# A change to a kernel

A Trainium2 kernel in Tile. Each change is traced through the code before it is run; then its result is given, and at the end why.

## The inputs

From the reference program:

~~~python
D_MODEL = 2048
BATCH = 1
SEQ = 256
DEPTH = 1
D_MIX = D_MODEL
D_POOL = D_MIX // 2
POOL_WINDOWS = (2, 4, 8, 16)
N_POOL_GROUPS = len(POOL_WINDOWS)
POOL_GROUP_DIM = D_POOL // N_POOL_GROUPS
D_GLA = D_MIX - D_POOL
GLA_HEADS = 4
GLA_DV = D_GLA // GLA_HEADS
GLA_DK_TOTAL = D_GLA // 2
GLA_DK = GLA_DK_TOTAL // GLA_HEADS
GLA_GATE_RANK = 16
GATE_LOGIT_NORMALIZER = 16.0
CHUNK = 64
D_IN = D_POOL + 2 * GLA_DK_TOTAL + 2 * D_GLA + GLA_GATE_RANK
D_FF = 5632
EPS = 1e-6
DEPTH_2 = 2
HEAD_DIM = 128
N_HEADS_A = D_MODEL // HEAD_DIM
N_KV_A = 4
ROT_DIM = HEAD_DIM // 4
IDX_HEADS = 16
IDX_DIM = 64
IDX_ROT = IDX_DIM // 4
TOPK_MAX = 256
N_HEADS_B = D_MODEL // HEAD_DIM
N_KV_B = 4
BLOCK_Q = 128
PLE_DIM = 256
ROPE_THETA = 500000.0
LN_EPS = 1e-5
N_A_LAYERS = DEPTH_2 // 2
N_B_LAYERS = DEPTH_2 - N_A_LAYERS
ALPHA = (2.0 * DEPTH_2) ** 0.25
BETA = (8.0 * DEPTH_2) ** -0.25
WIDTH_A = N_HEADS_A * HEAD_DIM
KVW_A = N_KV_A * HEAD_DIM
WIDTH_B = N_HEADS_B * HEAD_DIM
def setup_inputs(seed=0):
    out = dict(first_inputs(seed))
    for name, value in second_inputs(seed + 1).items():
        if name != "x":
            out[name + "_2"] = value
    return out
def setup_inputs(seed=0):
    import zlib
    import numpy as np
    out = dict(_drawn_inputs(seed))
    spreads = {}
    factors = {'ffn1_norm': 6.188,
     'mix_norm': 3.862,
     'b_alpha': 8.0,
     'gla_norm': 8.0,
     'ffn2_norm': 8.0,
     'final_norm': 3.204}
    for name, (base, spread) in spreads.items():
        noise = np.random.default_rng([zlib.crc32(name.encode()), seed]).standard_normal(out[name].shape)
        drawn = base * np.exp(spread * noise) if base else spread * noise
        out[name] = __import__('jax').numpy.asarray(drawn.astype(out[name].dtype))
    for name, factor in factors.items():
        out[name] = (out[name] * factor).astype(out[name].dtype)
    return out
~~~

## The kernel

This version passes the check below. Parts that the changes do not touch are left out, as marked.

~~~python
import math
from contextlib import ExitStack
import numpy as np
import concourse.bass as bass
import concourse.tile as tile
from concourse import mybir
from concourse._compat import with_exitstack
F32 = mybir.dt.float32
F32R = mybir.dt.float32r
I32 = mybir.dt.int32
AF = mybir.ActivationFunctionType
OP = mybir.AluOpType
AX = mybir.AxisListType
P = 128
S = 256
TB = S // P
D = 2048
NB = D // 512
D_FF = 5632
D_POOL = 1024
GLA_DK = 128
GLA_DV = 256
WINDOWS = (2, 4, 8, 16)
EPS = 1e-6
LN_EPS = 1e-5
HD = 128
N_SEL = 64
ROPE_THETA = 500000.0
ALPHA = 4.0 ** 0.25
BIG = 3.0e38
NEG = -1.0e30
B_BUFS = 28
RAW_BUFS = 4
WH_BUFS = 4
WL_BUFS = 4
ST_BUFS = 8
G_BUFS = 5
WARM = 11
class Split:
    def __init__(self, h, l):
        self.h = h
        self.l = l
        self.done = [False] * TB
class Block:
    def __init__(self, ctx, tc):
        self.tc = tc
        self.nc = tc.nc
        self.pend = []
        self.consts = ctx.enter_context(tc.tile_pool(name="consts", bufs=1))
        self.big = ctx.enter_context(tc.tile_pool(name="big", bufs=B_BUFS))
        self.wp = ctx.enter_context(tc.tile_pool(name="wp", bufs=RAW_BUFS))
        self.stp = ctx.enter_context(tc.tile_pool(name="stp", bufs=ST_BUFS))
        self.gp = ctx.enter_context(tc.tile_pool(name="gp", bufs=G_BUFS))
        self.sm = ctx.enter_context(tc.tile_pool(name="sm", bufs=4))
        self.ps = ctx.enter_context(tc.tile_pool(name="ps", bufs=1, space=bass.MemoryType.PSUM))
    def b4(self, shape, name, dt=F32):
        return self.big.tile(shape, dt, name=name, tag="b4")
    def st(self, shape, name, dt=F32):
        return self.stp.tile(shape, dt, name=name, tag="st")
    def small(self, shape, name, dt=F32, bufs=4):
        return self.sm.tile(shape, dt, name=name, tag=name, bufs=bufs)
    def acc(self):
        return self.ps.tile([P, 512], F32, name="acc", tag="acc", bufs=4)
    def tp(self, shape):
        return self.ps.tile(shape, F32, name="tp", tag="tp", bufs=2)
    def at(self, shape):
        return self.ps.tile(shape, F32, name="at", tag="at", bufs=2)
    def later(self, n, fn, *args):
        self.pend.append([n, fn, args])
    def run_next(self):
        _, fn, args = self.pend.pop(0)
        fn(*args)
    def tick(self):
        due, rest = [], []
        for item in self.pend:
            item[0] -= 1
            (due if item[0] <= 0 else rest).append(item)
        self.pend = rest
        for _, fn, args in due:
            fn(*args)
    def until(self, cond):
        while not cond():
            self.run_next()
    def gain(self, row, nb, eng=None):
        t = self.gp.tile([P, 512], F32, name="gain", tag="gain")
        src = bass.AP(tensor=row.tensor, offset=row.offset + nb * 512, ap=[[0, P], [1, 512]])
        (eng or self.nc.gpsimd).dma_start(t, src)
        return t
    def gemm(self, lhs, kts, w, n0, nw, evac):
        nc = self.nc
        accs = [self.acc() for _ in range(TB)]
        n = len(kts)
        for c in range(0, n, 2):
            pair = kts[c:c + 2]
            m = len(pair)
            raw = self.wp.tile([P, 2, 512], F32, name="raw", tag="raw", bufs=RAW_BUFS)
            wh = self.wp.tile([P, 2, 512], F32R, name="wh", tag="wh", bufs=WH_BUFS)
            wl = self.wp.tile([P, 2, 512], F32R, name="wl", tag="wl", bufs=WL_BUFS)
            nc.sync.dma_start(raw[:, :m, :nw],
                              w[pair[0] * P:(pair[0] + m) * P, n0:n0 + nw].rearrange("(j p) n -> p j n", p=P))
            nc.scalar.activation(wh[:, :m, :nw], raw[:, :m, :nw], AF.Copy)
            nc.vector.tensor_sub(wl[:, :m, :nw], raw[:, :m, :nw], wh[:, :m, :nw].bitcast(F32))
            for j, kt in enumerate(pair):
                first = c + j == 0
                last = c + j == n - 1
                for tb in range(TB):
                    h, l = lhs(kt, tb)
                    o = accs[tb][:, :nw]
                    nc.tensor.matmul(o, h, wh[:, j, :nw], start=first, stop=False)
                    nc.tensor.matmul(o, h, wl[:, j, :nw], start=False, stop=False)
                    nc.tensor.matmul(o, l, wh[:, j, :nw], start=False, stop=last)
            self.tick()
        for tb in range(TB):
            evac(tb, accs[tb][:, :nw])
    def new_T(self, name):
        return Split(self.b4([P, 4, S], name + "h", F32R), self.b4([P, 4, S], name + "l", F32R))
    def lhs_of(self, tiles, base=0):
        def f(kt, tb):
            q = (kt - base) // 4
            self.until(lambda: q < len(tiles) and tiles[q] is not None and tiles[q].done[tb])
            t = tiles[q]
            i = (kt - base) % 4
            return t.h[:, i, tb * P:(tb + 1) * P], t.l[:, i, tb * P:(tb + 1) * P]
        return f
    def transpose4(self, nat, n=4):
        p = self.tp([P, n, P])
        for i in range(n):
            self.nc.tensor.transpose(p[:, i, :], nat[:, i * P:(i + 1) * P], self.ident)
        return p
    def to_T(self, nat, T, tb):
        nc = self.nc
        p = self.transpose4(nat)
        sl = slice(tb * P, (tb + 1) * P)
        nc.scalar.activation(T.h[:, :, sl], p, AF.Copy)
        nc.vector.tensor_sub(T.l[:, :, sl], p, T.h[:, :, sl].bitcast(F32))
        T.done[tb] = True
    def to_T32(self, nat, T, tb, n=4):
        p = self.transpose4(nat, n)
        self.nc.scalar.activation(T[:, :n, tb * P:(tb + 1) * P], p, AF.Copy)
    def rsqrt(self, out, src, scale, eps, n):
        nc = self.nc
        v = self.small([P, n], f"rsv{n}", bufs=2)
        t = self.small([P, n], f"rst{n}", I32, bufs=2)
        y = self.small([P, n], f"rsy{n}", bufs=2)
        a = self.small([P, n], f"rsa{n}", bufs=2)
        nc.vector.tensor_scalar(v, src, scale, eps, op0=OP.mult, op1=OP.add)
        nc.vector.tensor_scalar(t, v.bitcast(I32), 1, None, op0=OP.logical_shift_right)
        nc.vector.tensor_scalar(y.bitcast(I32), t, -1.0, float(0x5f3759df), op0=OP.mult, op1=OP.add)
        for i in range(3):
            nc.vector.tensor_mul(a, y, v)
            nc.vector.scalar_tensor_tensor(a, a, -0.5, y, op0=OP.mult, op1=OP.mult)
            nc.vector.scalar_tensor_tensor(out if i == 2 else y, a, 1.5, y, op0=OP.add, op1=OP.mult)
    def warm(self):
        nc = self.nc
        z = self.small([P, 512], "warm", mybir.dt.bfloat16, bufs=1)
        nc.vector.memset(z, 0.0)
        p = self.at([P, 512])
        for i in range(WARM):
            nc.tensor.matmul(p, z[:, :P], z, start=True, stop=True)
    def setup(self):
        nc = self.nc
        c = self.consts
        self.ident = c.tile([P, P], F32, name="ident")
        nc.gpsimd.memset(self.ident, 0.0)
        nc.gpsimd.affine_select(out=self.ident, in_=self.ident, compare_op=OP.not_equal, fill=1.0,
                                base=0, pattern=[[-1, P]], channel_multiplier=1)
    def setup_mix(self, w_alpha, b_alpha, gla_norm, pool_scale):
        nc = self.nc
        c = self.consts
        def blocks(name, val, keep):
            t = c.tile([P, P], F32, name=name)
            nc.gpsimd.memset(t, 0.0)
            for b in range(2):
                nc.gpsimd.memset(t[b * 64:(b + 1) * 64, b * 64:(b + 1) * 64], val)
            base, pat, cm = keep
            nc.gpsimd.affine_select(out=t, in_=t, compare_op=OP.is_ge, fill=0.0, base=base,
                                    pattern=[[pat, P]], channel_multiplier=cm)
            return t
        g = 1.0 / 16.0
        self.Lc = blocks("Lc", g, (0, 1, -1))
        self.Uc = blocks("Uc", g, (-1, -1, 1))
        mf = blocks("mf", 1.0, (0, 1, -1))
        self.mask = c.tile([P, P], I32, name="mask")
        nc.vector.tensor_copy(self.mask, mf)
        self.Cc = c.tile([P, 2], F32, name="Cc")
        nc.gpsimd.memset(self.Cc, 0.0)
        for b in range(2):
            nc.gpsimd.memset(self.Cc[b * 64:(b + 1) * 64, b:b + 1], g)
        self.waug = self.st([32, 512], "waug")
        nc.gpsimd.memset(self.waug, 0.0)
        nc.gpsimd.dma_start(self.waug[0:16, :], w_alpha)
        nc.gpsimd.dma_start(self.waug[16:17, :], b_alpha)
        self.gn = c.tile([P, GLA_DV], F32, name="gn")
        nc.gpsimd.dma_start(self.gn, bass.AP(tensor=gla_norm.tensor, offset=gla_norm.offset,
                                             ap=[[0, P], [1, GLA_DV]]))
        psn = self.small([32, P], "psn", bufs=1)
        nc.gpsimd.memset(psn, 0.0)
        nc.gpsimd.dma_start(psn[0:8, :], pool_scale.rearrange("o (a p) -> (o a) p", p=P))
        pp = self.tp([P, 32])
        nc.tensor.transpose(pp, psn, self.ident[0:32, 0:32])
        self.pscale = c.tile([P, 8], F32, name="pscale")
        nc.vector.tensor_copy(self.pscale, pp[:, 0:8])
        self.edge = c.tile([P, 16, 9], F32, name="edge")
# ... lines 204 to 206 left out
    def setup_rope(self, positions):
        nc = self.nc
        c = self.consts
        inv = c.tile([P, 16], F32, name="inv")
# ... lines 211 to 213 left out
        posi = c.tile([P, TB], I32, name="posi")
        nc.gpsimd.dma_start(posi, positions.rearrange("o (t p) -> p (o t)", p=P))
        posf = c.tile([P, TB], F32, name="posf")
        nc.vector.tensor_copy(posf, posi)
        ang = c.tile([P, TB, 16], F32, name="ang")
        for tb in range(TB):
            nc.vector.tensor_scalar(ang[:, tb, :], inv, posf[:, tb:tb + 1], None, op0=OP.mult)
        self.cos = c.tile([P, TB, 16], F32, name="cos")
        self.sin = c.tile([P, TB, 16], F32, name="sin")
# ... lines 223 to 261 left out
        def load(nb):
            t = self.b4([P, TB, 512], f"x{nb}")
            self.gt[nb] = self.gain(row, nb, nc.sync)
            nc.sync.dma_start(t, x[:, nb * 512:(nb + 1) * 512].rearrange("(t p) n -> p t n", p=P))
            self.x4.append(t)
        def part(nb):
            if nb + 1 < NB:
                load(nb + 1)
            for tb in range(TB):
                self.norm_part(nb, tb, now=True)
            if nb == NB - 1:
                self.norm_end()
        load(0)
        for nb in range(NB):
            self.later(1 << 30, part, nb)
        self.XT = self.XTn
    def norm_begin(self, row):
        self.ss = self.small([P, TB, NB], "ss", bufs=2)
        self.XTn = []
        self.grow = row
        self.gt = {}
        self.rstd = self.small([P, TB], "rstd", bufs=2)
    def norm_part(self, nb, tb, keep=False, now=False):
        nc = self.nc
        if tb == 0:
# ... lines 287 to 298 left out
    def norm_end(self):
        nc = self.nc
        s = self.small([P, TB], "ssum", bufs=2)
        nc.vector.tensor_reduce(s, self.ss, axis=AX.X, op=OP.add)
        self.rsqrt(self.rstd, s, 1.0 / D, EPS, TB)
    def norm_after(self, row, keep=False):
        def f(nb, tb):
            if nb == 0 and tb == 0:
                self.norm_begin(row)
            self.norm_part(nb, tb, keep)
            if nb == NB - 1 and tb == TB - 1:
                self.norm_end()
                self.XT = self.XTn
        return f
    def ffn(self, w_in, w_out, after):
        nc = self.nc
        XT = self.lhs_of(self.XT)
        rstd = self.rstd
        nblk = D_FF // 512
        half = (nblk + 1) // 2
        for part in range(2):
            b0 = part * half
            blks = list(range(b0, min(nblk, b0 + half)))
            HT = []
            for j in blks:
                s = self.b4([P, TB, 512], "silu")
                HTj = self.new_T("ht")
                HT.append(HTj)
                def ev_gate(tb, p):
                    nc.scalar.activation(s[:, tb, :], p, AF.Silu, scale=rstd[:, tb:tb + 1])
                def ev_up(tb, p):
                    nc.vector.scalar_tensor_tensor(s[:, tb, :], p, rstd[:, tb:tb + 1], s[:, tb, :],
                                                   op0=OP.mult, op1=OP.mult)
                    self.later(1, self.to_T, s[:, tb, :], HTj, tb)
                self.gemm(XT, list(range(16)), w_in, j * 512, 512, ev_gate)
                self.gemm(XT, list(range(16)), w_in, D_FF + j * 512, 512, ev_up)
            lhs = self.lhs_of(HT, base=b0 * 4)
            kts = list(range(b0 * 4, b0 * 4 + 4 * len(blks)))
            for nb in range(NB):
                def ev_out(tb, p):
                    x = self.x4[nb][:, tb, :]
                    nc.vector.scalar_tensor_tensor(x, p, 0.5, x, op0=OP.mult, op1=OP.add)
                    if part == 1:
                        after(nb, tb)
                self.gemm(lhs, kts, w_out, nb * 512, 512, ev_out)
    def mix(self, w_in, w_pool, w_out, after):
        nc = self.nc
        XT = self.lhs_of(self.XT)
        rstd = self.rstd
        K16 = list(range(16))
        rq = self.small([P, TB], "rq", bufs=1)
        nc.vector.tensor_scalar(rq, rstd, GLA_DK ** -0.5, None, op0=OP.mult)
        rn = self.small([P, TB, 32], "rn32", bufs=1)
        nc.gpsimd.memset(rn, 1.0)
        rT = self.small([32, S], "rT", bufs=1)
        la = self.b4([P, TB, 512], "la")
        EB = self.b4([P, TB, 512], "EB")
        EI = self.b4([P, TB, 512], "EI")
        ET = self.b4([P, TB, 512], "ET")
        gg = [self.b4([P, TB, 512], "gg") for _ in range(2)]
        dec = self.small([P, 4, 4], "dec", bufs=1)
        def gate_cols(tb, p, c0, n):
            c = c0
            while c < c0 + n:
                e = min(c0 + n, (c // 512 + 1) * 512)
                nc.scalar.activation(gg[c // 512][:, tb, c % 512:c % 512 + e - c], p[:, c - c0:e - c0], AF.Silu,
                                     scale=rstd[:, tb:tb + 1])
                c = e
        def r_trans(tb):
            q = self.tp([32, P])
            nc.tensor.transpose(q, rn[:, tb, :], self.ident)
            nc.vector.tensor_copy(rT[:, tb * P:(tb + 1) * P], q)
        def r_alpha(tb):
            z = self.at([P, 512])
            nc.tensor.matmul(z, rT[:, tb * P:(tb + 1) * P], self.waug, start=True, stop=True)
            ab = self.st([P, 512], "ab")
            nc.scalar.activation(ab, z, AF.Abs)
            nc.vector.tensor_scalar(la[:, tb, :], z, 0.0, None, op0=OP.min)
            nc.scalar.activation(ab, ab, AF.Exp, scale=-1.0)
            nc.scalar.activation(ab, ab, AF.Ln, bias=1.0)
            nc.vector.tensor_sub(la[:, tb, :], la[:, tb, :], ab)
        def r_cum(tb):
            bc = self.at([P, 512])
            nc.tensor.matmul(bc, self.Lc, la[:, tb, :], start=True, stop=True)
            nc.scalar.activation(EB[:, tb, :], bc, AF.Exp)
            nc.scalar.activation(EI[:, tb, :], bc, AF.Exp, scale=-1.0)
        def r_tail(tb):
            tl = self.at([P, 512])
            nc.tensor.matmul(tl, self.Uc, la[:, tb, :], start=True, stop=True)
            nc.scalar.activation(ET[:, tb, :], tl, AF.Exp)
        def r_dec():
            d = self.at([P, 4, 4])
            for h in range(4):
                for t in range(TB):
                    nc.tensor.matmul(d[:, h, 2 * t:2 * t + 2], la[:, t, h * P:(h + 1) * P], self.Cc,
                                     start=True, stop=True)
            nc.scalar.activation(dec, d, AF.Exp)
        def ev_r(tb, p):
            nc.vector.tensor_scalar(rn[:, tb, 0:16], p[:, 328:344], rstd[:, tb:tb + 1], None, op0=OP.mult)
            gate_cols(tb, p, 696, 328)
            self.later(1, r_trans, tb)
            self.later(2 + tb, r_alpha, tb)
            self.later(4 + tb, r_cum, tb)
            self.later(5 + tb, r_tail, tb)
            if tb == TB - 1:
                self.later(7, r_dec)
        self.gemm(XT, K16, w_in, 3768, 344, ev_r)
        kT = self.b4([P, 4, S], "kinvT")
        qT = self.b4([P, 4, S], "qdecT")
        scT = self.b4([P, TB, 4, P], "scT")
        nc.gpsimd.memset(scT, 0.0)
        vn = [self.b4([P, TB, 512], "vn") for _ in range(2)]
        def ev_k(tb, p):
            for t in (EI, ET):
                nc.vector.scalar_tensor_tensor(t[:, tb, :], p, rstd[:, tb:tb + 1], t[:, tb, :],
                                               op0=OP.mult, op1=OP.mult)
            self.later(1, self.to_T32, EI[:, tb, :], kT, tb)
        def sc_part(tb):
            sc = self.at([P, 4, P])
            sl = slice(tb * P, (tb + 1) * P)
            for h in range(4):
                nc.tensor.matmul(sc[:, h, :], kT[:, h, sl], qT[:, h, sl], start=True, stop=True)
            nc.vector.copy_predicated(scT[:, tb], self.mask[:, None, :].to_broadcast([P, 4, P]), sc)
        def ev_q(tb, p):
            nc.vector.scalar_tensor_tensor(EB[:, tb, :], p, rq[:, tb:tb + 1], EB[:, tb, :],
                                           op0=OP.mult, op1=OP.mult)
            self.later(1, self.to_T32, EB[:, tb, :], qT, tb)
            self.later(3 + tb, sc_part, tb)
        self.gemm(XT, K16, w_in, 1536, 512, ev_k)
        self.gemm(XT, K16, w_in, 1024, 512, ev_q)
        St = {}
        def kv_part(c, hp):
# ... lines 431 to 435 left out
            for e in range(2):
                h = 2 * hp + e
                nc.tensor.matmul(kv[:, e, :], ET[off:off + 64, tb, h * P:(h + 1) * P],
                                 vn[hp][off:off + 64, tb, e * GLA_DV:(e + 1) * GLA_DV], start=True, stop=True)
            if c == 0:
# ... lines 441 to 447 left out
            def ev_v(tb, p):
                nc.scalar.activation(vn[vb][:, tb, :], p, AF.Copy, scale=rstd[:, tb:tb + 1])
                if vb == 1 and tb == 1:
                    for c in range(3):
                        for hp in range(2):
                            self.later(1 + 2 * c + hp, kv_part, c, hp)
            self.gemm(XT, K16, w_in, 2048 + vb * 512, 512, ev_v)
        yT = [None, None, self.new_T("yt"), self.new_T("yt")]
        def gnorm(hp, tb):
            tv = gg[hp][:, tb, :].rearrange("p (a b) -> p a b", a=2)
            nc.vector.tensor_mul(tv, tv, self.gn[:, None, :].to_broadcast([P, 2, GLA_DV]))
# ... lines 459 to 486 left out
            def ev_g(tb, p):
                gate_cols(tb, p, g0, 348)
                if g0:
                    for hp in range(2):
                        self.later(1, gnorm, hp, tb)
                    self.later(2 + 3 * tb, o_part, tb)
            self.gemm(XT, K16, w_in, 3072 + g0, 348, ev_g)
        uT, wpt = {}, {}
        def window(pb, gi):
# ... lines 496 to 499 left out
            while sh < w:
                A = self.b4([P, 2, S], "win")
# ... lines 502 to 506 left out
            nc.vector.tensor_mul(prev[:, :, :w - 1], prev[:, :, :w - 1],
                                 ed[:, None, :].to_broadcast([P, 2, w - 1]))
            nc.vector.scalar_tensor_tensor(u2, prev, 1.0 / w, u2, op0=OP.mult, op1=OP.subtract)
        def pool_mm(pb, gi):
            T = yT[pb]
            for dt in range(2):
                yp = self.at([P, S])
                for ct in range(2):
                    nc.tensor.matmul(yp, wpt[pb][:, gi, ct, dt * P:(dt + 1) * P], uT[pb][:, 2 * gi + ct, :],
                                     start=ct == 0, stop=ct == 1)
                i = 2 * gi + dt
                pc = self.pscale[:, 4 * pb + i:4 * pb + i + 1]
                nc.scalar.activation(T.h[:, i, :], yp, AF.Copy, scale=pc)
                nc.vector.scalar_tensor_tensor(T.l[:, i, :], yp, pc, T.h[:, i, :].bitcast(F32),
                                               op0=OP.mult, op1=OP.subtract)
            if gi == 1:
                T.done = [True] * TB
        for pb in range(2):
            wpt[pb] = self.b4([P, 2, 2, 256], "wpt")
            nc.gpsimd.dma_start(wpt[pb], w_pool[2 * pb:2 * pb + 2].rearrange("g (c p) d -> p g c d", p=P))
            uT[pb] = self.b4([P, 4, S], "uT")
            yT[pb] = self.new_T("yt")
            def ev_p(tb, p):
                u = self.st([P, 512], "un")
                nc.scalar.activation(u, p, AF.Copy, scale=rstd[:, tb:tb + 1])
                self.later(1, self.to_T32, u, uT[pb], tb)
                self.later(2, window, pb, tb)
                self.later(4, pool_mm, pb, tb)
            self.gemm(XT, K16, w_in, pb * 512, 512, ev_p)
        order = list(range(8, 16)) + list(range(8))
        lhs = self.lhs_of(yT)
        for nb in range(NB):
            def ev_o(tb, p):
                x = self.x4[nb][:, tb, :]
                nc.vector.tensor_add(x, p, x)
                after(nb, tb)
            self.gemm(lhs, order, w_out, nb * 512, 512, ev_o)
    def out_proj(self, yT, w, scale, s_ap):
        nc = self.nc
        self.stats = self.small([P, TB, NB, 6], "stats", bufs=1)
        lhs = self.lhs_of(yT)
        for nb in range(NB):
            def ev(tb, p):
                x = self.x4[nb][:, tb, :]
                sc = scale if s_ap is None else s_ap[:, tb:tb + 1]
                nc.vector.scalar_tensor_tensor(x, x, sc, p, op0=OP.mult, op1=OP.add)
                nc.vector.bn_stats(self.stats[:, tb, nb, :], x)
            self.gemm(lhs, list(range(16)), w, nb * 512, 512, ev)
    def ln_ple(self, i, ln_g, ln_b, w_ple, w_gate, after):
        nc = self.nc
        mv = self.small([P, TB, 2], "mv", bufs=2)
        rs = self.small([P, TB], "lnrs", bufs=2)
        for tb in range(TB):
            nc.vector.bn_aggr(mv[:, tb, :], self.stats[:, tb])
        self.rsqrt(rs, mv[:, :, 1], 1.0, LN_EPS, TB)
        pp = [self.b4([P, TB, 512], "pp") for _ in range(NB)]
        def lhs(kt, tb):
            sl = slice(tb * P, (tb + 1) * P)
            return self.pT[i][:, kt, sl], self.pT[i][:, 2 + kt, sl]
        for nb in range(NB):
            def ev_pp(tb, a):
                nc.scalar.activation(pp[nb][:, tb, :], a, AF.Copy)
            self.gemm(lhs, [0, 1], w_ple, nb * 512, 512, ev_pp)
        XT = []
        def part(nb):
            g = self.gain(ln_g, nb)
            b = self.gain(ln_b, nb)
            T = self.new_T("xt")
            for tb in range(TB):
                x = self.x4[nb][:, tb, :]
                nc.vector.scalar_tensor_tensor(x, x, mv[:, tb, 0:1], g, op0=OP.subtract, op1=OP.mult)
                nc.vector.scalar_tensor_tensor(x, x, rs[:, tb:tb + 1], b, op0=OP.mult, op1=OP.add)
                self.to_T(x, T, tb)
            XT.append(T)
        self.until(lambda: not self.pend)
        for nb in range(NB):
            self.later(1 << 30, part, nb)
        lhs2 = self.lhs_of(XT)
        for nb in range(NB):
            def ev_gate(tb, a):
                x = self.x4[nb][:, tb, :]
                sg = self.st([P, 512], "sg")
                nc.scalar.activation(sg, a, AF.Sigmoid)
                nc.vector.tensor_mul(sg, sg, pp[nb][:, tb, :])
                nc.vector.tensor_add(x, x, sg)
                after(nb, tb)
            self.gemm(lhs2, list(range(16)), w_gate, nb * 512, 512, ev_gate)
    def load_p(self, i, p):
        nc = self.nc
        pn = self.st([P, TB, 256], "pn")
        nc.gpsimd.dma_start(pn, p.rearrange("(t p) n -> p t n", p=P))
        T = self.b4([P, 4, S], "pT", F32R)
        t = self.tp([P, TB, 2, P])
        for tb in range(TB):
            for j in range(2):
                nc.tensor.transpose(t[:, tb, j, :], pn[:, tb, j * P:(j + 1) * P], self.ident)
        for tb in range(TB):
            sl = slice(tb * P, (tb + 1) * P)
            nc.scalar.activation(T[:, 0:2, sl], t[:, tb], AF.Copy)
            nc.vector.tensor_sub(T[:, 2:4, sl], t[:, tb], T[:, 0:2, sl].bitcast(F32))
        self.pT[i] = T
    def mixer_a(self, w_in):
        nc = self.nc
        XT = self.lhs_of(self.XT)
        rstd = self.rstd
        K16 = list(range(16))
        ikT = self.small([P, 2, S], "ikT", bufs=1)
        nc.gpsimd.memset(ikT, 0.0)
        iw = self.small([P, TB, 16], "iw", bufs=1)
        groups = ((2, 5888, 336, 4), (0, 5120, 384, 6), (1, 5504, 384, 6))
        iqT = {}
        def ik_trans(t, tb):
            q = self.tp([P, P])
            nc.tensor.transpose(q, t, self.ident)
            for e in range(2):
                rows = slice(64 * e, 64 * e + 64)
                nc.vector.tensor_copy(ikT[rows, e, tb * P:(tb + 1) * P], q[rows, :])
# ... lines 624 to 658 left out
        for gi, n0, nw, heads in groups:
# ... lines 660 to 683 left out
        def ev_k(tb, p):
            t = self.st([P, 512], "kn")
            nc.scalar.activation(t, p, AF.Copy, scale=rstd[:, tb:tb + 1])
            self.rope(t, tb, 4, HD, 16)
            self.later(2, self.to_T32, t, kT, tb)
        def ev_v(tb, p):
            nc.scalar.activation(vn[:, tb, :], p, AF.Copy, scale=rstd[:, tb:tb + 1])
# ... lines 691 to 712 left out
        def ptrans(n, qb, sb, ctx):
            t = self.tp([P, 4, P])
            for h in range(4):
                nc.tensor.transpose(t[:, h, :], ctx["P", qb][:, h, sb * P:(sb + 1) * P], self.ident)
            pt = ctx["PT", qb, sb] = self.st([P, 4, P], "PT")
            nc.scalar.activation(pt, t, AF.Copy)
        def attend(n, qb, ctx):
            o = self.at([P, 4, HD])
            for h in range(4):
                for sb in range(qb + 1):
                    nc.tensor.matmul(o[:, h, :], ctx["PT", qb, sb][:, h, :], vn[:, sb, n * HD:(n + 1) * HD],
                                     start=sb == 0, stop=sb == qb)
            y = self.st([P, 512], "ya")
            for h in range(4):
                sl = slice(h * HD, (h + 1) * HD)
                nc.vector.scalar_tensor_tensor(y[:, sl], o[:, h, :], ctx["rc", qb][:, h:h + 1],
                                               ctx["gate"][:, qb, sl], op0=OP.mult, op1=OP.mult)
            self.later(1, self.to_T, y, yT[n], qb)
        def q_block(n, ctx):
            ctx["q"] = self.b4([P, 4, S], "qT")
            def ev(tb, p):
                t = self.st([P, 512], "qn")
                nc.scalar.activation(t, p, AF.Copy, scale=rstd[:, tb:tb + 1])
                self.rope(t, tb, 4, HD, 16)
                self.later(2, self.to_T32, t, ctx["q"], tb)
                if tb == TB - 1:
                    self.later(3, score, n, 0, ctx)
                    self.later(4, score, n, 1, ctx)
                    self.later(6, ptrans, n, 0, 0, ctx)
                    self.later(7, ptrans, n, 1, 0, ctx)
                    self.later(8, ptrans, n, 1, 1, ctx)
                    if n < 3:
                        self.later(9, attend, n, 0, ctx)
                        self.later(10, attend, n, 1, ctx)
            self.gemm(XT, K16, w_in, 512 * n, 512, ev)
        def gate_block(n, ctx):
            g = ctx["gate"] = self.b4([P, TB, 512], "gate")
            def ev(tb, p):
                nc.scalar.activation(g[:, tb, :], p, AF.Silu, scale=rstd[:, tb:tb + 1])
                if n == 3:
                    self.later(1 + tb, attend, n, tb, ctx)
            self.gemm(XT, K16, w_in, 3072 + 512 * n, 512, ev)
        return self.grouped(q_block, gate_block, yT)
    def grouped(self, q_block, gate_block, yT):
        for n in range(4):
            ctx = {}
            yT.append(self.new_T("yt"))
            for f in ((gate_block, q_block) if n < 3 else (q_block, gate_block)):
                f(n, ctx)
        return yT
    def mixer_b(self, w_kv, w_in):
        nc = self.nc
        c = self.consts
        Mn = c.tile([P, P], F32, name="Mn")
        nc.gpsimd.memset(Mn, -1.0)
        nc.gpsimd.affine_select(out=Mn, in_=Mn, compare_op=OP.is_ge, fill=0.0, base=0, pattern=[[-1, P]],
                                channel_multiplier=1)
        On = c.tile([P, P], F32, name="On")
        nc.gpsimd.memset(On, -1.0)
        XT = self.lhs_of(self.XT)
        K16 = list(range(16))
        kT = self.b4([P, 4, S], "kT")
        vn = self.b4([P, TB, 512], "vn")
        yT = []
        def ev_k(tb, p):
            t = self.st([P, 512], "kn")
            nc.scalar.activation(t, p, AF.Copy)
            self.later(1, self.to_T32, t, kT, tb)
        def ev_v(tb, p):
            nc.scalar.activation(vn[:, tb, :], p, AF.Copy)
        self.gemm(XT, K16, w_kv, 0, 512, ev_k)
        self.gemm(XT, K16, w_kv, 512, 512, ev_v)
        def strict(t):
            nc.gpsimd.affine_select(out=t, in_=t, compare_op=OP.is_gt, fill=0.0, base=0,
                                    pattern=[[0, 4], [1, P]], channel_multiplier=-1)
        def z_part(n, qb, sb, ctx):
            z = ctx["z", qb, sb] = self.at([P, 4, P])
            nc.tensor.matmul(z, kT[:, n, sb * P:(sb + 1) * P], ctx["q"][:, :, qb * P:(qb + 1) * P],
                             start=True, stop=True)
            sp = ctx["sp", qb, sb] = self.st([P, 4, P], "sp")
            nc.scalar.activation(sp, z, AF.Abs)
            nc.scalar.activation(sp, sp, AF.Exp, scale=-1.0)
            nc.scalar.activation(sp, sp, AF.Ln, bias=1.0)
            nc.vector.scalar_tensor_tensor(sp, z, 0.0, sp, op0=OP.max, op1=OP.add)
            if sb == qb:
                strict(sp)
        def a_part(n, qb, sb, ctx):
            z = ctx["z", qb, sb]
            nc.tensor.matmul(z, Mn, ctx["sp", qb, sb], start=False, stop=sb == qb, skip_group_check=True)
            for s2 in range(sb + 1, qb + 1):
                nc.tensor.matmul(z, On, ctx["sp", qb, s2], start=False, stop=s2 == qb, skip_group_check=True)
            a = ctx["a", qb, sb] = self.st([P, 4, P], "aT")
            nc.scalar.activation(a, z, AF.Exp)
            if sb == qb:
                strict(a)
        def attend(n, qb, ctx):
            o = self.at([P, 4, HD])
            for h in range(4):
                for sb in range(qb + 1):
                    nc.tensor.matmul(o[:, h, :], ctx["a", qb, sb][:, h, :], vn[:, sb, n * HD:(n + 1) * HD],
                                     start=sb == 0, stop=sb == qb)
            y = self.st([P, 512], "ya")
            nc.vector.tensor_mul(y, o.rearrange("p h d -> p (h d)"), ctx["gate"][:, qb, :])
            self.later(1, self.to_T, y, yT[n], qb)
        def q_block(n, ctx):
            ctx["q"] = self.b4([P, 4, S], "qT")
            def ev(tb, p):
                t = self.st([P, 512], "qn")
                nc.scalar.activation(t, p, AF.Copy, scale=HD ** -0.5)
                self.later(1, self.to_T32, t, ctx["q"], tb)
                if tb == TB - 1:
                    self.later(2, z_part, n, 0, 0, ctx)
                    self.later(3, z_part, n, 1, 1, ctx)
                    self.later(4, a_part, n, 0, 0, ctx)
                    self.later(5, z_part, n, 1, 0, ctx)
                    self.later(6, a_part, n, 1, 1, ctx)
                    self.later(7, a_part, n, 1, 0, ctx)
                    if n < 3:
                        self.later(8, attend, n, 0, ctx)
                        self.later(9, attend, n, 1, ctx)
            self.gemm(XT, K16, w_in, 512 * n, 512, ev)
        def gate_block(n, ctx):
            g = ctx["gate"] = self.b4([P, TB, 512], "gate")
            def ev(tb, p):
                nc.scalar.activation(g[:, tb, :], p, AF.Silu)
                if n == 3:
                    self.later(1 + tb, attend, n, tb, ctx)
            self.gemm(XT, K16, w_in, 2048 + 512 * n, 512, ev)
        return self.grouped(q_block, gate_block, yT)
@with_exitstack
def two_block_kernel(ctx, tc, a, out):
    nc = tc.nc
    k = Block(ctx, tc)
    k.warm()
    k.setup()
    k.first_norm(a["x"][0], a["ffn1_norm"])
# ... lines 849 to 851 left out
    k.ffn(a["ffn2_w_in"][0], a["ffn2_w_out"][0],
          k.norm_after(bass.AP(tensor=a["final_norm"].tensor, offset=a["final_norm"].offset, ap=[[D, 1], [1, D]]),
                       keep=True))
    k.setup_rope(a["positions_2"])
    k.pT = {}
    yT = k.mixer_a(a["w_in_a_2"][0])
    ra = k.small([P, TB], "ralpha", bufs=1)
    nc.vector.tensor_scalar(ra, k.rstd, ALPHA, None, op0=OP.mult)
    k.load_p(0, a["p_2"][0, 0])
    k.out_proj(yT, a["w_o_a_2"][0], None, ra)
    XTn = []
    def to_next(nb, tb):
        if tb == 0:
            XTn.append(k.new_T("xt"))
        k.later(1, k.to_T, k.x4[nb][:, tb, :], XTn[nb], tb)
    k.ln_ple(0, a["ln_g_2"][0:1], a["ln_b_2"][0:1], a["w_ple_2"][0], a["w_ple_gate_2"][0], to_next)
    k.XT = XTn
    yT = k.mixer_b(a["w_kv_b_2"], a["w_in_b_2"][0])
    k.load_p(1, a["p_2"][1, 0])
    k.out_proj(yT, a["w_o_b_2"][0], ALPHA, None)
    def to_out(nb, tb):
        nc.sync.dma_start(out[0, tb * P:(tb + 1) * P, nb * 512:(nb + 1) * 512], k.x4[nb][:, tb, :])
    k.ln_ple(1, a["ln_g_2"][1:2], a["ln_b_2"][1:2], a["w_ple_2"][1], a["w_ple_gate_2"][1], to_out)
_INS = ['x', 'ffn1_norm', 'ffn1_w_in', 'ffn1_w_out', 'mix_norm', 'w_in_mix', 'w_pool', 'pool_scale', 'w_alpha',
# ... lines 876 to 878 left out
_OUTS = [((1, S, D), 'float32')]
def kernel(**inputs):
# ... lines 881 to 887 left out
    for name in _INS:
        a = _np.ascontiguousarray(inputs[name])
        arrays[f"in_{name}_dram"] = a
        args[name] = nc.dram_tensor(f"in_{name}_dram", a.shape, _mybir.dt.from_np(a.dtype), kind="ExternalInput").ap()
    outs = []
    for i, (shape, dtype) in enumerate(_OUTS):
        dt = _mybir.dt.from_np(_np.dtype(dtype))
        outs.append(nc.dram_tensor(f"out_{i}_dram", shape, dt, kind="ExternalOutput").ap())
# ... lines 896 to 900 left out
~~~

## The check

Each version is built for the chip and then run in the instruction-level simulator with its race detector on. The run must end, and the outputs must be finite and agree with the reference within bounds. A version can fail by a data race, a semaphore race, a deadlock, NaN or inf, wrong values, a read of memory that it has not written, or a refusal by the build. The simulator fills memory that was never written with NaN and refuses most reads of bytes that still belong to an earlier tile. Tile gives a tile its slot at its first write; tiles of one tag take their slots in the order in which the code first writes them, while other ready work may be reordered; a deadlock over slots is found when the kernel is built.

## Change 1, to the kernel above

~~~diff
--- before.py
+++ after.py
@@ -34,7 +34,7 @@
 WH_BUFS = 4
 WL_BUFS = 4
 ST_BUFS = 8
-G_BUFS = 5
+G_BUFS = 4
 WARM = 11
 class Split:
     def __init__(self, h, l):
@@ -87,31 +87,35 @@
         (eng or self.nc.gpsimd).dma_start(t, src)
         return t
     def gemm(self, lhs, kts, w, n0, nw, evac):
-        nc = self.nc
-        accs = [self.acc() for _ in range(TB)]
+        self.gemms(lhs, kts, [(w, n0, nw, evac)])
+    def gemms(self, lhs, kts, blocks):
+        nc = self.nc
+        accs = [[self.acc() for _ in range(TB)] for _ in blocks]
         n = len(kts)
         for c in range(0, n, 2):
             pair = kts[c:c + 2]
             m = len(pair)
-            raw = self.wp.tile([P, 2, 512], F32, name="raw", tag="raw", bufs=RAW_BUFS)
-            wh = self.wp.tile([P, 2, 512], F32R, name="wh", tag="wh", bufs=WH_BUFS)
-            wl = self.wp.tile([P, 2, 512], F32R, name="wl", tag="wl", bufs=WL_BUFS)
-            nc.sync.dma_start(raw[:, :m, :nw],
-                              w[pair[0] * P:(pair[0] + m) * P, n0:n0 + nw].rearrange("(j p) n -> p j n", p=P))
-            nc.scalar.activation(wh[:, :m, :nw], raw[:, :m, :nw], AF.Copy)
-            nc.vector.tensor_sub(wl[:, :m, :nw], raw[:, :m, :nw], wh[:, :m, :nw].bitcast(F32))
-            for j, kt in enumerate(pair):
-                first = c + j == 0
-                last = c + j == n - 1
-                for tb in range(TB):
-                    h, l = lhs(kt, tb)
-                    o = accs[tb][:, :nw]
-                    nc.tensor.matmul(o, h, wh[:, j, :nw], start=first, stop=False)
-                    nc.tensor.matmul(o, h, wl[:, j, :nw], start=False, stop=False)
-                    nc.tensor.matmul(o, l, wh[:, j, :nw], start=False, stop=last)
-            self.tick()
-        for tb in range(TB):
-            evac(tb, accs[tb][:, :nw])
+            for (w, n0, nw, evac), acc in zip(blocks, accs):
+                raw = self.wp.tile([P, 2, 512], F32, name="raw", tag="raw", bufs=RAW_BUFS)
+                wh = self.wp.tile([P, 2, 512], F32R, name="wh", tag="wh", bufs=WH_BUFS)
+                wl = self.wp.tile([P, 2, 512], F32R, name="wl", tag="wl", bufs=WL_BUFS)
+                nc.sync.dma_start(raw[:, :m, :nw],
+                                  w[pair[0] * P:(pair[0] + m) * P, n0:n0 + nw].rearrange("(j p) n -> p j n", p=P))
+                nc.scalar.activation(wh[:, :m, :nw], raw[:, :m, :nw], AF.Copy)
+                nc.vector.tensor_sub(wl[:, :m, :nw], raw[:, :m, :nw], wh[:, :m, :nw].bitcast(F32))
+                for j, kt in enumerate(pair):
+                    first = c + j == 0
+                    last = c + j == n - 1
+                    for tb in range(TB):
+                        h, l = lhs(kt, tb)
+                        o = acc[tb][:, :nw]
+                        nc.tensor.matmul(o, h, wh[:, j, :nw], start=first, stop=False)
+                        nc.tensor.matmul(o, h, wl[:, j, :nw], start=False, stop=False)
+                        nc.tensor.matmul(o, l, wh[:, j, :nw], start=False, stop=last)
+                self.tick()
+                if c + 2 >= n:
+                    for tb in range(TB):
+                        evac(tb, acc[tb][:, :nw])
     def new_T(self, name):
         return Split(self.b4([P, 4, S], name + "h", F32R), self.b4([P, 4, S], name + "l", F32R))
     def lhs_of(self, tiles, base=0):
@@ -140,16 +144,8 @@
     def rsqrt(self, out, src, scale, eps, n):
         nc = self.nc
         v = self.small([P, n], f"rsv{n}", bufs=2)
-        t = self.small([P, n], f"rst{n}", I32, bufs=2)
-        y = self.small([P, n], f"rsy{n}", bufs=2)
-        a = self.small([P, n], f"rsa{n}", bufs=2)
-        nc.vector.tensor_scalar(v, src, scale, eps, op0=OP.mult, op1=OP.add)
-        nc.vector.tensor_scalar(t, v.bitcast(I32), 1, None, op0=OP.logical_shift_right)
-        nc.vector.tensor_scalar(y.bitcast(I32), t, -1.0, float(0x5f3759df), op0=OP.mult, op1=OP.add)
-        for i in range(3):
-            nc.vector.tensor_mul(a, y, v)
-            nc.vector.scalar_tensor_tensor(a, a, -0.5, y, op0=OP.mult, op1=OP.mult)
-            nc.vector.scalar_tensor_tensor(out if i == 2 else y, a, 1.5, y, op0=OP.add, op1=OP.mult)
+        nc.gpsimd.tensor_scalar(v, src, scale, eps, op0=OP.mult, op1=OP.add)
+        nc.gpsimd.tensor_tensor(out, v, self.mhalf[:, :n], op=OP.pow)
     def warm(self):
         nc = self.nc
         z = self.small([P, 512], "warm", mybir.dt.bfloat16, bufs=1)
@@ -160,6 +156,8 @@
     def setup(self):
         nc = self.nc
         c = self.consts
+        self.mhalf = c.tile([P, 4], F32, name="mhalf")
+        nc.gpsimd.memset(self.mhalf, -0.5)
         self.ident = c.tile([P, P], F32, name="ident")
         nc.gpsimd.memset(self.ident, 0.0)
         nc.gpsimd.affine_select(out=self.ident, in_=self.ident, compare_op=OP.not_equal, fill=1.0,
@@ -330,8 +328,12 @@
                     nc.vector.scalar_tensor_tensor(s[:, tb, :], p, rstd[:, tb:tb + 1], s[:, tb, :],
                                                    op0=OP.mult, op1=OP.mult)
                     self.later(1, self.to_T, s[:, tb, :], HTj, tb)
-                self.gemm(XT, list(range(16)), w_in, j * 512, 512, ev_gate)
-                self.gemm(XT, list(range(16)), w_in, D_FF + j * 512, 512, ev_up)
+                pair = [(w_in, j * 512, 512, ev_gate), (w_in, D_FF + j * 512, 512, ev_up)]
+                if j == 0:
+                    self.gemms(XT, list(range(16)), pair)
+                else:
+                    for b in pair:
+                        self.gemms(XT, list(range(16)), [b])
             lhs = self.lhs_of(HT, base=b0 * 4)
             kts = list(range(b0 * 4, b0 * 4 + 4 * len(blks)))
             for nb in range(NB):
@@ -398,10 +400,10 @@
             gate_cols(tb, p, 696, 328)
             self.later(1, r_trans, tb)
             self.later(2 + tb, r_alpha, tb)
-            self.later(4 + tb, r_cum, tb)
-            self.later(5 + tb, r_tail, tb)
+            self.later(5 + tb, r_cum, tb)
+            self.later(6 + tb, r_tail, tb)
             if tb == TB - 1:
-                self.later(7, r_dec)
+                self.later(8, r_dec)
         self.gemm(XT, K16, w_in, 3768, 344, ev_r)
         kT = self.b4([P, 4, S], "kinvT")
         qT = self.b4([P, 4, S], "qdecT")
@@ -531,7 +533,7 @@
                 nc.scalar.activation(u, p, AF.Copy, scale=rstd[:, tb:tb + 1])
                 self.later(1, self.to_T32, u, uT[pb], tb)
                 self.later(2, window, pb, tb)
-                self.later(4, pool_mm, pb, tb)
+                self.later(5, pool_mm, pb, tb)
             self.gemm(XT, K16, w_in, pb * 512, 512, ev_p)
         order = list(range(8, 16)) + list(range(8))
         lhs = self.lhs_of(yT)
@@ -578,22 +580,25 @@
                 nc.vector.scalar_tensor_tensor(x, x, rs[:, tb:tb + 1], b, op0=OP.mult, op1=OP.add)
                 self.to_T(x, T, tb)
             XT.append(T)
-        self.until(lambda: not self.pend)
+        assert not self.pend
         for nb in range(NB):
             self.later(1 << 30, part, nb)
         lhs2 = self.lhs_of(XT)
+        evs = []
         for nb in range(NB):
-            def ev_gate(tb, a):
+            def ev_gate(tb, a, nb=nb):
                 x = self.x4[nb][:, tb, :]
                 sg = self.st([P, 512], "sg")
                 nc.scalar.activation(sg, a, AF.Sigmoid)
                 nc.vector.tensor_mul(sg, sg, pp[nb][:, tb, :])
                 nc.vector.tensor_add(x, x, sg)
                 after(nb, tb)
-            self.gemm(lhs2, list(range(16)), w_gate, nb * 512, 512, ev_gate)
+            evs.append((w_gate, nb * 512, 512, ev_gate))
+        for blocks in (evs[0:2], evs[2:3], evs[3:4]):
+            self.gemms(lhs2, list(range(16)), blocks)
     def load_p(self, i, p):
         nc = self.nc
-        pn = self.st([P, TB, 256], "pn")
+        pn = self.small([P, TB, 256], "pn", bufs=1)
         nc.gpsimd.dma_start(pn, p.rearrange("(t p) n -> p t n", p=P))
         T = self.b4([P, 4, S], "pT", F32R)
         t = self.tp([P, TB, 2, P])
@@ -741,24 +746,21 @@
                     self.later(6, ptrans, n, 0, 0, ctx)
                     self.later(7, ptrans, n, 1, 0, ctx)
                     self.later(8, ptrans, n, 1, 1, ctx)
-                    if n < 3:
-                        self.later(9, attend, n, 0, ctx)
-                        self.later(10, attend, n, 1, ctx)
+                    self.later(9, attend, n, 0, ctx)
+                    self.later(10, attend, n, 1, ctx)
             self.gemm(XT, K16, w_in, 512 * n, 512, ev)
         def gate_block(n, ctx):
             g = ctx["gate"] = self.b4([P, TB, 512], "gate")
             def ev(tb, p):
                 nc.scalar.activation(g[:, tb, :], p, AF.Silu, scale=rstd[:, tb:tb + 1])
-                if n == 3:
-                    self.later(1 + tb, attend, n, tb, ctx)
             self.gemm(XT, K16, w_in, 3072 + 512 * n, 512, ev)
         return self.grouped(q_block, gate_block, yT)
     def grouped(self, q_block, gate_block, yT):
         for n in range(4):
             ctx = {}
             yT.append(self.new_T("yt"))
-            for f in ((gate_block, q_block) if n < 3 else (q_block, gate_block)):
-                f(n, ctx)
+            q_block(n, ctx)
+            gate_block(n, ctx)
         return yT
     def mixer_b(self, w_kv, w_in):
         nc = self.nc
@@ -823,20 +825,17 @@
                 if tb == TB - 1:
                     self.later(2, z_part, n, 0, 0, ctx)
                     self.later(3, z_part, n, 1, 1, ctx)
-                    self.later(4, a_part, n, 0, 0, ctx)
-                    self.later(5, z_part, n, 1, 0, ctx)
-                    self.later(6, a_part, n, 1, 1, ctx)
-                    self.later(7, a_part, n, 1, 0, ctx)
-                    if n < 3:
-                        self.later(8, attend, n, 0, ctx)
-                        self.later(9, attend, n, 1, ctx)
+                    self.later(5, a_part, n, 0, 0, ctx)
+                    self.later(7, z_part, n, 1, 0, ctx)
+                    self.later(8, a_part, n, 1, 1, ctx)
+                    self.later(10, a_part, n, 1, 0, ctx)
+                    self.later(11, attend, n, 0, ctx)
+                    self.later(12, attend, n, 1, ctx)
             self.gemm(XT, K16, w_in, 512 * n, 512, ev)
         def gate_block(n, ctx):
             g = ctx["gate"] = self.b4([P, TB, 512], "gate")
             def ev(tb, p):
                 nc.scalar.activation(g[:, tb, :], p, AF.Silu)
-                if n == 3:
-                    self.later(1 + tb, attend, n, tb, ctx)
             self.gemm(XT, K16, w_in, 2048 + 512 * n, 512, ev)
         return self.grouped(q_block, gate_block, yT)
 @with_exitstack
~~~

### Trace

1. The diff, hunk by hunk.
 - `G_BUFS` 5 to 4: tag `gain`, 2 KiB per slot.
 - `gemm` becomes `gemms` over a list of blocks: tags `acc`, `raw`, `wh`, `wl`, one `tick` per block and pair.
 - `rsqrt`: the Newton steps on VectorE become two GpSimd instructions; tags `rst`, `rsy`, `rsa` go; new const `mhalf` [P, 4].
 - `ffn`: gate and up of `j == 0` run as one pair.
 - `mix`: `r_cum`, `r_tail`, `r_dec`, `pool_mm` one tick later.
 - `ln_ple`: an assert for the drain; the first two gate blocks paired; `nb=nb` bound.
 - `load_p`: `pn` moves from `st` to its own tag, one slot.
 - `mixer_a`, `grouped`, `mixer_b`: q before gate for every n; attends always queued from q; delays in `mixer_b` changed.

2. Gains: can four slots block? In `ln_ple`, `part` takes `g` and `b` and reads both before the next part, so the fifth gain follows the reads of the first. In `first_norm`, `load(nb + 1)` precedes `norm_part(nb)`, so two are live. A norm has NB = 4 gains in all. Part of `norm_part` is left out; the printed order shows no cycle.

3. `gemms` with two blocks. First writes of `acc`: block 0 tb 0, tb 1, then block 1 tb 0, tb 1: four slots for `bufs=4`. PSUM is 4 + 2 + 2 = 8 banks, as the specification of 8 banks allows. Could the pair wait on itself? Every earlier evacuation is emitted before the pair's first matmul and reads only finished accumulators. Block 0 evacuates at c = 14 after its own `stop=last`; block 1 then finishes pair 14 in other banks. The Trainium skill, PSUM page, says that `first_mm` clears bits of its own bank only, so interleaved groups in four banks do not clear each other. `first` is c + j == 0 for each block: right.

4. Weights under the pair: each block's `raw`, `wh`, `wl` are written and read within its turn; four slots each rotate, with releases always earlier in the code. `zip` rebinds `evac` per block and calls it in the same turn, so no late binding.

5. `ffn`, j = 0: `s` is written by `ev_gate` after block 0's pair 14, and `ev_up` reads it after block 1's. Is `rstd` ready? In `first_norm`, `norm_end` runs in part 3, forced by `until` at kt 12, before either evacuation; elsewhere it runs in the preceding evacuation. The order of first writes in `b4` (s, then HT) is unchanged.

6. `rsqrt`. `mhalf` is filled in `setup`, before `first_norm`. Visible callers pass n = TB = 2 with sources `s` and `mv[:, :, 1]`, both SBUF, so the GpSimd ban on PSUM is not met. The width 4 serves n up to 4; a call in the left-out `o_part` cannot be checked. Values are a variance or mean square plus eps, positive, so power -0.5 is finite. The Trainium skill does not say whether `pow` is served in GpSimd's `tensor_tensor`; nothing printed refuses it. The dependency from `v` to the second instruction crosses no partitions, and Tile orders it through `v`.

7. `mix` delays. The `ev_k` gemm has 8 ticks: r_trans 1, r_alpha 2 and 3, r_cum 5 and 6, r_tail 6 and 7, r_dec 8. `tick` comes before the evacuation, so EI and ET are written before `ev_k` reads them, and `la` at 2 and 3 precedes r_cum. The last fits with no tick to spare, and `dec` is written at tick 8.

8. `pool_mm` at 5. For pb = 1 this falls in the first output gemm. That takes kts 8..15 in four ticks, 0..3 in two more, then asks yT[1] after six. Tick 5 has run both gi, so `T.done` is set. uT is written at tick 1. No other printed first write in `b4` lies between ticks 4 and 5.

9. The assert. `out_proj` gives 4 x 8 = 32 ticks and queues nothing. Mixer items end at tick 11 (A) and 13 (B) after the last q evacuation, 8 of which are in the gate gemm. `ev_pp` adds four more ticks. The list is empty; the assert holds.

10. Does a paired `ev_gate` change x before `part` reads it? Both blocks evacuate only at c = 14, and `until` for kt 12 has forced part 3 by then. XT holds split copies, so later changes to x do not matter. `to_next` appends XTn in order 0, 1, 2, 3, as the evacuations go. `b4`: x4 4 + pp 4 + XT 8 + pT 1 + XTn 8 = 25 of 28.

11. `mixer_a`. PT at 6, 7, 8; gate written at tick 8's evacuation; attends 9 and 10 follow it, in the next gemm. Transposes at 10 and 11; `out_proj` asks yT[3] after 8 + 6 = 14 ticks. For n < 3 the next q is first written after tick 16, by which time the old gate and q have been read. `score` is left out, but its delays are unaltered.

12. `mixer_b`, tag `at`, two slots: z00 at 2, z11 at 3, a00 at 5 ends z00, z10 at 7, a11 at 8 ends z11, a10 at 10 ends z10, attends 11 and 12. Never three live, and every release stands before the next claim. For `st`: at tick 10, sp11, a00, sp10, a11 and a10 are five of eight; `ya` follows. yT[3] is done at 13, again before 14. z keeps its bits: no other matmul touches its bank between z_part and a_part.

13. Space. `pn` adds 2 x 256 x 4 = 2048 bytes, `gain` loses 512 x 4 = 2048. `mhalf` adds 16 bytes; the removed `rst2`, `rsy2`, `rsa2` free at least 3 x 2 x 8 = 48, and with slot padding the count of tiles still falls by more than one. No growth. The second `pn` waits for transposes emitted in the first `load_p`.

14. No fault was found. The riskiest new access is z10's claim of an `at` slot while z11 is held; it closes by `self.later(5, a_part, n, 0, 0, ctx)` standing before `self.later(7, z_part, n, 1, 0, ctx)`. What is left open is `pow` on GpSimd and the unseen caller of `rsqrt`. The forecast is that it passes.

Verdict before the run: it passes the check (chance of passing: 86 in 100).

### Result

The version passed the check.

## Why change 1 passed

A near version deadlocked:

~~~text
DeadlockException: Deadlock detected!
Tile gain_20052 (needed by I-20053, InstDMACopy from kernel.py::87) is waiting for a slot of tag 'gain' (without tag= or offset=, a tile's tag is its name) of pool 'gp' (bufs=5); all of that tag's slots are held by gain_19858, gain_19860, gain_19954, gain_19956, gain_20050.
Tile at_18986 (needed by I-18987, InstMatmult from kernel.py::817) is waiting for a slot of tag 'at' (without tag= or offset=, a tile's tag is its name) of pool 'ps' (bufs=2); all of that tag's slots are held by at_18927, at_18960.
[cut]
~~~

From that version to this one (the hunks that bear on the fault; 5 others are left out):

~~~diff
--- before.py
+++ after.py
@@ -763,6 +760,6 @@
             ctx = {}
             yT.append(self.new_T("yt"))
-            for f in ((gate_block, q_block) if n < 3 else (q_block, gate_block)):
-                f(n, ctx)
+            q_block(n, ctx)
+            gate_block(n, ctx)
         return yT
     def mixer_b(self, w_kv, w_in):
@@ -833,7 +830,6 @@
                     self.later(8, a_part, n, 1, 1, ctx)
                     self.later(10, a_part, n, 1, 0, ctx)
-                    if n < 3:
-                        self.later(11, attend, n, 0, ctx)
-                        self.later(12, attend, n, 1, ctx)
+                    self.later(11, attend, n, 0, ctx)
+                    self.later(12, attend, n, 1, ctx)
             self.gemm(XT, K16, w_in, 512 * n, 512, ev)
         def gate_block(n, ctx):
@@ -841,6 +837,4 @@
             def ev(tb, p):
                 nc.scalar.activation(g[:, tb, :], p, AF.Silu)
-                if n == 3:
-                    self.later(3 + tb, attend, n, tb, ctx)
             self.gemm(XT, K16, w_in, 2048 + 512 * n, 512, ev)
         return self.grouped(q_block, gate_block, yT)
~~~

The weak place is the two-slot tag `at` where one head group of `mixer_b` meets the next. The near version ran gate then q for n < 3, but q then gate for n = 3, so q(2) and q(3) stood together, eight ticks apart. Counted from q(2)'s evacuation, z00(3) falls at 8 + 2 = 10 and z11(3) at 11, both slots held. `self.later(12, attend, n, 1, ctx)` of n = 2 needs a third at tick 12, and a00(3), which ends z00(3), comes only at 13.

The message fits: `at_18986`, wanted by a matmul, likely attend(2, 1); holders `at_18927` and `at_18960`, likely z00(3) and z11(3). a00(3) cannot slip ahead: its `aT` shares tag `st` with that attend's `ya`, and first writes within a tag keep code order. That order is the stated Tile rule; the tick counts come from the code. The `gain` wait is likely downstream.

Here `q_block(n, ctx)` then `gate_block(n, ctx)` put sixteen ticks between q evacuations, so attends at 11 and 12 precede the next z00 at 18. The gate is evacuated at tick 8, before them. The kernel before the change had the same adjacency, but attends at 8 and 9 preceded z00(3) at 10.

The trace in hindsight. The forecast was right. Step 12 decided it: within one group its `at` and `st` counts hold. But step 12 did not run two consecutive groups together; the sixteen-tick spacing appears only in step 11, for `mixer_a`, and step 14 named z10's claim inside a group as the riskiest, not the meeting of groups.

The result settles that the build and simulator accept `pow` in GpSimd's `tensor_tensor`, that the assert holds, and that four gains suffice; the chip is not run. Steps 2, 6 and 11 touched left-out lines of `norm_part`, `o_part` and `score`.

To carry over. When delays of queued work are lengthened or block order changes, run the ticks of two consecutive groups together and count claims and releases of each small tag, including first-write order in any second tag the releasing work needs.
